# A change to a kernel

A Trainium2 kernel in raw Bass. Each change is traced through the code before it is run; then its result is given, and at the end why.

## The inputs

From the reference program:

~~~python
D_MODEL = 1024
BATCH = 1
SEQ = 256
DEPTH = 1
HEAD_DIM = D_MODEL // 16
N_FOX_HEADS = 8
N_MOBA_HEADS = 8
FOX_WIDTH = N_FOX_HEADS * HEAD_DIM
MOBA_WIDTH = N_MOBA_HEADS * HEAD_DIM
IN_COLS = 3 * FOX_WIDTH + N_FOX_HEADS + 3 * MOBA_WIDTH + 2 * D_MODEL
Q_BLOCK = 128
MOBA_BLOCK = 256
MOBA_TOPK = 3
MOBA_Q_CHUNK = 32
PEER_HEADS = 8
PEER_N_KEYS = 128
PEER_N_EXPERTS = PEER_N_KEYS * PEER_N_KEYS
PEER_TOPK = 16
PEER_QUERY_DIM = 256
PEER_HALF = PEER_QUERY_DIM // 2
PEER_TOKEN_CHUNK = 128
EPS = 1e-6
NEG = -1e30
kernel_name = "hybrid_fox_moba_peer_adaln_block"
_drawn_inputs = setup_inputs
def setup_inputs(seed: int = 0) -> dict:
    key = jax.random.key(seed)
    ks = jax.random.split(key, 20)
    D = D_MODEL
    nrm = lambda k, shape, s: jax.random.normal(k, shape, jnp.float32) * s
    return {
        "x": nrm(ks[0], (BATCH, SEQ, D), 1.0),
        "c": nrm(ks[1], (BATCH, D), 1.0),
        "w_ada": nrm(ks[2], (DEPTH, D, 6 * D), D ** -0.5),
        "b_ada": nrm(ks[3], (DEPTH, 6 * D), 0.02),
        "norm1_g": 1.0 + nrm(ks[4], (DEPTH, D), 0.05),
        "w_in": nrm(ks[5], (DEPTH, D, IN_COLS), D ** -0.5),
        "b_fgate": jnp.linspace(1.0, 4.0, N_FOX_HEADS, dtype=jnp.float32)[None, :] + nrm(ks[6], (DEPTH, N_FOX_HEADS), 0.1),
        "fox_q_g": 1.0 + nrm(ks[7], (DEPTH, HEAD_DIM), 0.05),
        "fox_k_g": 1.0 + nrm(ks[8], (DEPTH, HEAD_DIM), 0.05),
        "moba_q_g": 1.0 + nrm(ks[9], (DEPTH, HEAD_DIM), 0.05),
        "moba_k_g": 1.0 + nrm(ks[10], (DEPTH, HEAD_DIM), 0.05),
        "w_up_fox": nrm(ks[11], (DEPTH, FOX_WIDTH, D), FOX_WIDTH ** -0.5),
        "w_up_moba": nrm(ks[12], (DEPTH, MOBA_WIDTH, D), MOBA_WIDTH ** -0.5),
        "w_out": nrm(ks[13], (DEPTH, D, D), D ** -0.5),
        "norm2_g": 1.0 + nrm(ks[14], (DEPTH, D), 0.05),
        "w_peer_q": nrm(ks[15], (DEPTH, D, PEER_HEADS * PEER_QUERY_DIM), D ** -0.5),
        "peer_sub_keys": nrm(ks[16], (DEPTH, PEER_HEADS, 2, PEER_N_KEYS, PEER_HALF), PEER_HALF ** -0.5),
        "peer_u": nrm(ks[17], (DEPTH, PEER_N_EXPERTS, D), D ** -0.5),
        "peer_v": nrm(ks[18], (DEPTH, PEER_N_EXPERTS, D), (PEER_HEADS * PEER_TOPK) ** -0.5),
    }
def setup_inputs(seed=0):
    import zlib
    import numpy as np
    out = dict(_drawn_inputs(seed))
    spreads = {}
    factors = {'b_ada': 3.555,
     'norm1_g': 3.81,
     'fox_q_g': 8.0,
     'fox_k_g': 8.0,
     'moba_q_g': 8.0,
     'moba_k_g': 8.0,
     'norm2_g': 7.963}
    for name, (base, spread) in spreads.items():
        noise = np.random.default_rng([zlib.crc32(name.encode()), seed]).standard_normal(out[name].shape)
        drawn = base * np.exp(spread * noise) if base else spread * noise
        out[name] = jnp.asarray(drawn.astype(out[name].dtype))
    for name, factor in factors.items():
        out[name] = (out[name] * factor).astype(out[name].dtype)
    return out
~~~

## The kernel

This version passes the check below. Parts that the changes do not touch are left out, as marked.

~~~python
import math
from contextlib import ExitStack
import concourse.bass as bass
from concourse import mybir
F32 = mybir.dt.float32
F32R = mybir.dt.float32r
U32 = mybir.dt.uint32
I32 = mybir.dt.int32
ALU = mybir.AluOpType
ACT = mybir.ActivationFunctionType
AX_X = mybir.AxisListType.X
P = 128
EPS = 1e-6
NEG = -1e30
HD = 64
HEADS = 8
TOPK = 16
LISTS = 2 * HEADS
# ... lines 19 to 21 left out
NW = 4
NHI = 6
NLO = 4
ND = 8
# ... lines 26 to 28 left out
QK = (QA, KA, QB, KB)
NZ_QKV = 6
LAG = 2
HEAD_PAIRS = HEADS // 2
LOW_ROW = 32
NZ = 10
NGATE = NZ - NZ_QKV
ADA = 12
ADA_FIRST = 4
# ... lines 38 to 41 left out
ITEMS = [(t, g, p) for t in range(2) for g in range(2) for p in range(HEAD_PAIRS)]
ALL_STEPS = len(ITEMS) + LAG + 1
ADA_LATE = {3: 6, 6: 7, 10: 8, 14: 9}
GATE2 = (10, 11)
ADA_LATE_FIRST = min(ADA_LATE.values())
# ... lines 47 to 53 stand in the diff
ALONE = 4
Y_PARTS = [[slice(0, 512), slice(512, 1024)], [slice(0, 512), slice(512, 768), slice(768, 1024)]]
LAST_PART = (1, 2)
def y_parts_before(t):
    return sum(len(parts) for parts in Y_PARTS[:t])
# ... lines 59 to 69 left out
def plan_buffers():
    order, waiting = [], list(BUFFERS)
    fills, last, table = {}, {}, []
    for n in range(ROWS):
        while waiting and waiting[0][1] <= n:
            order.insert(0, waiting.pop(0)[0]) if n else order.append(waiting.pop(0)[0])
        name = order.pop(0)
        order.append(name)
        table.append((name, fills.get(name, 0), last.get(name)))
# ... lines 79 to 84 stand in the diff
    if t == 0 and m < 2:
        return [m]
    return [m - 1, m] if m % 2 == 1 else []
def z_order(tiles):
    items = []
    behind = []
    for c in range(NZ_QKV):
        items += [("z", c, t) for t in range(tiles)]
        if c - 1 in ADA_DURING:
            items.append(("ada", ADA_DURING[c - 1]))
        if c == QA:
            items.append("f")
        if c == KB:
            items.append("Fcol")
    return items
def query_items(t, m):
    return [("qp", t, m)] + [("sc", t, m)] * (len(scored(t, m)) > 0)
def psum_plan(tiles):
    items = [("xT", t, h) for t in range(tiles) for h in range(2)]
    items += z_order(tiles)
    for u in range(ALL_STEPS):
        for what, i in (("S", u), ("PT", u - LAG), ("y", u - LAG - 1)):
            if 0 <= i < len(ITEMS):
# ... lines 108 to 115 stand in the diff
    items += [("up", 1, 1, 0), ("up", 1, 0, 1), ("up", 1, 1, 1)]
    items += [("mixT", 1, 0), ("ada", GATE2[0]), ("mixT", 1, 1)]
    items += [("o", 1, q) for q in range(2)]
    items.append(("ada", GATE2[1]))
    later = [(SLOT["h2T1"], 0, [("h2T", 1, h) for h in range(2)])]
    for t in range(tiles):
        later += [(slot, 1, query_items(t, m)) for m, slot in enumerate(SLOT["queries"][t]) if slot is not None]
    for _, _, keys in sorted(later, key=lambda entry: entry[:2]):
        items += keys
    return {key: n for n, key in enumerate(items)}
def gate_blocks(u):
    return range(sum(GATE_STEP[:u]), sum(GATE_STEP[:u + 1]))
def block_kernel(nc, x, small, b_ada, b_fgate, norm2_g, ada_t, in_t, up_t, out_t, peer_t, keys_t, peer_uv, out):
    T, D = x.shape[1], x.shape[2]
    TILES = T // P
    KD = D // P
# ... lines 132 to 139 left out
    chunks = [("ada", n) for n in range(ADA_FIRST)]
# ... lines 141 to 143 left out
    chunk_no = {key: n for n, key in enumerate(chunks)}
    assert [chunk_no[key] % NW for key in (("up", 0), ("up", 1), ("out", 0), ("out", 1))] == [2, 3, 0, 1]
    table = plan_buffers()
    with ExitStack() as ctx:
        def sb(name, shape, dt=F32):
            return ctx.enter_context(nc.sbuf_tensor(name, shape, dt))
        def sem(name):
            return ctx.enter_context(nc.semaphore(name))
        ring = sb("ring", [P, NW, KD, 512])
        kz = sb("kz", [P, 2, HEAD_PAIRS, 2, T])
        v_sb = sb("v_sb", [P, TILES, 2, GW])
        with ExitStack() as first:
            def sb_first(name, shape):
                return first.enter_context(nc.sbuf_tensor(name, shape, F32R))
            hT_hi = sb_first("hT_hi", [P, KD, T])
            hT_lo = sb_first("hT_lo", [P, KD, T])
            w_hi = sb_first("w_hi", [P, NHI, 512])
            w_lo = sb_first("w_lo", [P, NLO, 512])
            sel = sb_first("sel", [P, HEADS, P])
        extra = sb("extra", [P, 2 * D])
        sc = sb("sc", [P, LISTS * P])
        tT = sb("tT", [P, TILES, KD, P])
        skT = sb("skT", [P, LISTS, P])
        diag = sb("diag", [P, ND, P])
        spare = sb("spare", [P, 2 * D])
        pads = diag[:, 0, 0:(KD + 1) * (2 * ADA_FIRST - 1)].rearrange("p (k c) -> p k c", k=KD + 1)
        mod_rows = diag[0:ADA_FIRST, 4:8, :].rearrange("p a n -> p (a n)")
        x_sb = sb("x_sb", [P, TILES, D])
        gates = sb("gates", [P, TILES, 4, 512])
        hT = gates[:, 0, :, :].rearrange("p a n -> p (a n)").rearrange("p (k t) -> p k t", t=T)
        h2 = gates[:, 0, :, :].rearrange("p a n -> p (a n)").rearrange("p (t d) -> p t d", t=TILES)
        rows = sb("rows", [P, 5, D])
        wide = rows[:, 3, :]
        score = sb("score", [P, NS, 2, T])
# ... lines 178 to 192 stand in the diff
        yT = sb("yT", [P, TILES, 2, 4, P])
        dist_i = yT[:, 0, 0, :, :].rearrange("p b n -> p (b n)")[:, 0:T].bitcast(I32)
        qp = sb("qp", [P, 2, 2, P])
        sm = sb("sm", [P, 140])
# ... lines 197 to 214 left out
        ss = sb("ss", [P, TILES * HEADS])
        sq4 = sb("sq4", [P, 4])
        root_of_one = sb("root_of_one", [P, 1])
        nrm = sb("nrm", [P, 4, TILES * HEADS])
# ... lines 219 to 255 left out
        halves = peer_uv.rearrange("r (a d) -> (r a) d", d=D)
# ... lines 257 to 270 left out
        s_chunk = [sem(f"chunk_landed{n}") for n in range(NW)]
        s_peer = [sem(f"query_weights_landed{n}") for n in range(4)]
        s_keys = sem("sub_keys_landed")
# ... lines 274 to 283 left out
        s_gate = sem("gate_product_ready")
# ... lines 285 to 294 left out
        s_var = sem("variance_ready")
        s_root = sem("root_ready")
# ... lines 297 to 305 left out
        s_norm2_row = sem("second_norm_factor_row_ready")
# ... lines 307 to 312 left out
        s_h_hi = sem("hT_hi_ready")
        s_h_lo = sem("hT_lo_ready")
        s_turned = sem("q_or_k_turned")
        s_turned_read = sem("q_or_k_in_sbuf")
# ... lines 317 to 322 stand in the diff
        s_warm = sem("root_of_one_ready")
        s_g0 = sem("top_scores_shifted")
        s_g1 = sem("top_scores_exp")
        s_eid = sem("expert_ids_ready")
# ... lines 327 to 339 left out
        def bank(key):
            if key in turned_no:
                n = turned_no[key] % 2
                return ps_y[:, n * 512:(n + 1) * 512]
            return banks[plan[key] % NB]
        def await_item(eng, key):
            if key in turned_no:
                eng.wait_ge(s_turned, turned_no[key] + 1)
            else:
                eng.wait_ge(s_item, plan[key] + 1)
        def read(ins, key):
            return ins.then_inc(s_turned_read if key in turned_no else s_bank[plan[key] % NB], 1)
        def await_read(eng, key):
            if key in turned_no:
                eng.wait_ge(s_turned_read, turned_no[key] + 1)
            else:
                eng.wait_ge(s_bank[plan[key] % NB], plan[key] // NB + 1)
        def await_chunk_read(eng, n):
# ... lines 358 to 362 left out
            elif m == QA:
                await_item(eng, ("z", QA, TILES - 1))
            else:
                eng.wait_ge(s_w_lo, (m + 1) * KD - PLAIN)
        def await_block(eng, j):
            n, k = j // KD, j % KD
            if k < KD - 1:
                eng.wait_ge(s_w_used, n * (KD - 1) + k + 1 - PLAIN)
            elif n < NZ_QKV:
                await_item(eng, ("z", n, TILES - 1))
            else:
                eng.wait_ge(s_gate, (n - NZ_QKV + 1) * TILES)
        def await_first_use(eng, name):
            if name in "VS":
                await_item(eng, ("qp", 1, 3))
            elif name == "E":
                await_item(eng, ("qp", 1, 5))
            elif name[0] == "K":
                await_item(eng, ("qp", 1, 7))
            elif name == "G":
                await_read(eng, ("up", 1, 1, 1))
            elif name in "WX":
                eng.wait_ge(s_h2, 2 * TILES)
            else:
                await_item(eng, {"0": ("o", 1, 0), "1": ("o", 1, 1), "2": ("up", 1, 1, 0), "3": ("up", 1, 1, 1)}[name[1]])
# ... lines 388 to 391 left out
        def _(sp):
            def chunk(n):
                what, m = chunks[n]
                if n >= NW:
                    await_chunk_read(sp, n - NW)
                dst = ring[:, n % NW, :, :]
                src = {"ada": ada_t, "z": in_t, "up": up_t, "out": out_t}[what][m]
                sp.dma_start(dst, src).then_inc(s_chunk[n % NW], 16)
            def peer_run(m, r):
                first, last = peer_from[m][r:r + 2]
                sp.dma_start(peer_runs[m][r], peer_t[m, :, first:last, :]).then_inc(s_peer[m], 16)
            sp.dma_start(sm[:], small).then_inc(s_small, 16)
            sp.dma_start(x_sb[:], x[0].rearrange("(t p) d -> p t d", p=P)).then_inc(s_x, 16)
            for n in range(ADA_FIRST - 1):
                chunk(n)
            n, part = ADA_FIRST - 1, KD // 2
            sp.dma_start(ring[:, n, 0:part, :], ada_t[n, :, 0:part, :]).then_inc(s_ada_half, 16)
            sp.dma_start(ring[:, n, part:KD, :], ada_t[n, :, part:KD, :]).then_inc(s_chunk[n], 16)
# ... lines 410 to 420 stand in the diff
            await_item(sp, ("y", 1, 1, HEAD_PAIRS - 1))
            for r in range(2):
                peer_run(1, r)
# ... lines 424 to 430 stand in the diff
            peer_run(3, 1)
            await_item(sp, ("qp", 1, 1))
            peer_run(3, 2)
            for t in range(TILES):
                for n, cut in enumerate(Y_PARTS[t]):
                    if (t, n) != LAST_PART:
                        sp.wait_ge(s_yrow, y_parts_before(t) + n + 1)
                        sp.dma_start(out[0, t * P:(t + 1) * P, cut], x_sb[:, t, cut]).then_inc(s_stored, 16)
            sp.wait_ge(s_stored, 16 * y_parts_before(TILES))
        @block.gpsimd
        def _(pool):
# ... lines 442 to 468 left out
            for n in range(ROWS):
# ... lines 470 to 480 left out
                if n >= ROWS - SPLIT:
                    late = n - ROWS + SPLIT
                    pool.wait_ge(s_late_id, 2)
                    pool.indirect_dma_start(
                        u_row(n), None, halves,
                        bass.IndirectOffsetOnAxis(ap=late_id[:, 0, late:late + 1], axis=0)).then_inc(s_uv[name], 16)
# ... lines 487 to 490 left out
            for late in range(SPLIT):
                pool.indirect_dma_start(
                    v_row(ROWS - SPLIT + late), None, halves,
                    bass.IndirectOffsetOnAxis(ap=late_id[:, 1, late:late + 1], axis=0)).then_inc(s_late_v[late], 16)
        @block.vector
        def _(dve):
            steps = [0]
            def link(ins):
                steps[0] += 1
                ins.then_inc(s_dve, 1)
                dve.wait_ge(s_dve, steps[0])
            roots = [0]
            def inverse_root(n, count):
                v, r, q, m = (nrm[:, j, 0:count] for j in range(4))
                roots[0] += 1
                dve.tensor_scalar(v, ss[:, 0:count], 1.0 / n, EPS, ALU.mult, ALU.add).then_inc(s_var, 1)
                dve.wait_ge(s_root, roots[0])
                link(dve.reciprocal(r, q))
                link(dve.tensor_tensor(m, r, r, ALU.mult))
                link(dve.tensor_tensor(m, m, v, ALU.mult))
                link(dve.tensor_scalar(m, m, -0.5, 1.5, ALU.mult, ALU.add))
                link(dve.tensor_tensor(v, r, m, ALU.mult))
            def partials(first, last):
                for j in range(first, last):
                    n, k = j // KD, j % KD
                    acc = ada_sums(n)
                    no = chunk_no["ada", n]
                    w = ring[:, no % NW, k, :]
                    if k == 0:
                        dve.wait_ge(s_chunk[no % NW], 16 * (no // NW + 1))
# ... lines 521 to 526 left out
            def low_parts(first, last):
                for j in range(first, min(last, NZ * KD)):
                    n, k = j // KD, j % KD
                    dve.wait_ge(s_w_hi, j + 1 - PLAIN)
                    if j >= PLAIN + NLO:
                        await_block(dve, j - NLO)
# ... lines 533 to 582 left out
            def h_low():
                for n in range(KD // 2):
                    cut = slice(2 * n, 2 * n + 2)
# ... lines 586 to 601 left out
            def forget_sums():
# ... lines 603 to 607 left out
                dve.tensor_tensor(F_parts[LOW_ROW:LOW_ROW + HEADS, :], a, F_parts[0:HEADS, :].bitcast(F32),
                                  ALU.subtract).then_inc(s_F_lo, 1)
            z_seen = [0]
            def norm_piece(c_, piece):
                first = QK.index(c_) * TILES
                if piece < TILES:
                    t = piece
                    dve.wait_ge(s_sq, TILES + first + t + 1)
# ... lines 616 to 619 left out
                elif piece <= 2 * TILES:
                    t = piece - TILES - 1
                    key = ("z", c_, t)
                    if z_seen[0] >= 2:
                        pc, pt = [(a, b) for a in QK for b in range(TILES)][z_seen[0] - 2]
                        await_item(dve, ("qkT", pc, pt))
# ... lines 626 to 632 left out
            for c_ in range(NZ_QKV):
# ... lines 634 to 651 left out
                if c_ == VB:
                    await_item(dve, "Fcol")
                    read(dve.tensor_copy(fcol[:].rearrange("p t h -> p (t h)"),
                                         bank("Fcol")[:, 0:TILES * HEADS]), "Fcol")
                    await_read(dve, "Fcol")
            def between(u):
# ... lines 658 to 660 left out
                first = ADA_LATE_FIRST * KD + sum(ADA_STEP[:u])
                partials(first, first + ADA_STEP[u])
            def attention():
                for u in range(ALL_STEPS):
                    if u < len(ITEMS):
# ... lines 666 to 668 left out
                        await_item(dve, key)
                        if u >= NS:
                            await_item(dve, ("PT",) + ITEMS[u - NS])
# ... lines 672 to 682 left out
                        await_read(dve, key)
                        dve.tensor_reduce(mx[:, g, 2 * p:2 * p + 2], score[:, u % NS, :, 0:nk], AX_X,
                                          ALU.min).then_inc(s_sc_max, 1)
                    if 1 <= u <= len(ITEMS):
                        t, g, p = ITEMS[u - 1]
                        dve.wait_ge(s_exp, u)
                        dve.reciprocal(rsum[:, g, 2 * p:2 * p + 2], rsum[:, g, 2 * p:2 * p + 2]).then_inc(s_inv, 1)
                    between(u)
            def norm2_scale():
                for n in (8, 9):
                    await_read(dve, ("ada", n))
                dve.wait_ge(s_g2, 16)
                dve.scalar_tensor_tensor(out=rows[:, 1, :], in0=rows[:, 1, :], scalar=1.0, in1=g2_row,
                                         op0=ALU.add, op1=ALU.mult).then_inc(s_norm2_row, 1)
                dve.wait_ge(s_norm2_row, 1)
            def up(t, c_, g):
                key = ("up", t, c_, g)
                cut = wide[:, c_ * 512:(c_ + 1) * 512]
                to = tmp[:, 0, :] if g else cut
                await_item(dve, key)
                dve.wait_ge(s_sigmoid, 4 * t + 2 * c_ + g + 1)
                if t and g == 0:
                    await_item(dve, ("mixT", t - 1, c_))
                read(dve.tensor_tensor(to, gates[:, t, 2 * g + c_, :], bank(key)[:], ALU.mult), key)
                await_read(dve, key)
# ... lines 708 to 735 stand in the diff
                    if half >= found:
                        for l in range(n):
                            ins = dve.max(values(l)[:, cut], scores(l))
                        link(ins)
                        for l in range(n):
                            ins = dve.max_index(indices(l)[:, cut], values(l)[:, cut], scores(l))
                        link(ins)
                    if half == 0:
                        for l in range(n):
                            ins = dve.match_replace(scores(l), values(l)[:, cut], scores(l), -3.0e38)
                        link(ins)
            def choose_first():
                await_read(dve, ("sc", 0, 0))
# ... lines 749 to 771 left out
                dve.scalar_tensor_tensor(out=eid[:, 0:EARLY], in0=pf[:, 0:EARLY], scalar=float(P),
                                         in1=pf[:, EARLY:2 * EARLY], op0=ALU.mult, op1=ALU.add).then_inc(s_eid, 1)
            def choose_keys(t, n):
                h, nh = GROUPS[t][n]
                await_read(dve, ("sc", t, h + nh - 1))
# ... lines 777 to 793 left out
            def choose_experts(t, n):
# ... lines 795 to 797 left out
                at = t * P + h * TOPK
                gt = g_sb[:, at:at + nk].rearrange("p (h k) -> p h k", k=TOPK)
                dve.tensor_tensor(gt, tp, tp[:, :, 0:1].to_broadcast([P, nh, TOPK]),
                                  ALU.subtract).then_inc(s_g0, 1)
# ... lines 802 to 822 left out
                dve.scalar_tensor_tensor(out=eid[:, at:at + nk][:, new], in0=m[:, new], scalar=float(P), in1=d[:, new],
                                         op0=ALU.mult, op1=ALU.add).then_inc(s_eid, nh)
# ... lines 825 to 834 left out
            def part_ids():
                dve.wait_ge(s_eid, NG + 1)
                for part in range(2):
                    dve.tensor_scalar(late_id[:, part, :], eid[:, ROWS - SPLIT:ROWS], 2.0, float(part),
                                      ALU.mult, ALU.add).then_inc(s_late_id, 1)
# ... lines 840 to 844 left out
            def dots(pair):
                for n in (2 * pair, 2 * pair + 1):
                    dve.wait_ge(s_uv[table[n][0]], 16 * (table[n][1] + 1))
                    at = n % (2 * TOPK)
                    dve.tensor_tensor_reduce(u_row(n), u_row(n), h2[:, n // P, :], 1.0, 0.0,
                                             ALU.mult, ALU.add, adot[:, at:at + 1]).then_inc(s_dot, 1)
            def finish(t):
                product = tmp[:].rearrange("p a n -> p (a n)")
                before = y_parts_before(t)
                for n, cut in enumerate(Y_PARTS[t]):
                    if t == 0 and n == 1:
                        dve.wait_ge(s_added, P)
                    else:
                        dve.wait_ge(s_y, t + min(n, 1) + 1)
                    dve.tensor_tensor(product[:, cut], ps_y[:, cut], rows[:, 4, cut], ALU.mult).then_inc(s_ytaken, 1)
                    dve.wait_ge(s_ytaken, before + n + 1)
# ... lines 861 to 873 stand in the diff
            for c_ in range(2):
                up(1, c_, 1)
            choose_keys(0, 0)
            choose_pairs(0, 0)
            choose_experts(0, 0)
            for half in range(2):
                lay(first_behind, half, lambda half=half: out_part(1, half))
            lay(first_behind, 1, lambda: norm2(1))
# ... lines 882 to 889 left out
        def _(act):
            rooted = [0]
            def root(count):
                rooted[0] += 1
                act.wait_ge(s_var, rooted[0])
                act.activation(nrm[:, 2, 0:count], nrm[:, 0, 0:count], ACT.Sqrt).then_inc(s_root, 1)
# ... lines 896 to 901 left out
            for t in range(TILES):
                squared = gates[:, 1, 2 * t:2 * t + 2, :].rearrange("p a n -> p (a n)")
                act.activation(squared, x_sb[:, t, :], ACT.Square, accum_out=ss[:, t:t + 1]).then_inc(s_sq, 1)
            root(TILES)
            act.wait_ge(s_zero_f, 2)
            act.activation(kz[:].rearrange("p g a j t -> p (g a j) t"),
                           fx[:, 0, :].unsqueeze(1).to_broadcast([P, 4 * HEAD_PAIRS, T]), ACT.Copy).then_inc(s_zero_k, 1)
            act.wait_ge(s_summed, ADA_FIRST)
            act.activation(mod_rows, ps_y[0:ADA_FIRST, 0:512], ACT.Copy).then_inc(s_mod_rows, 1)
# ... lines 911 to 919 left out
            def h_high():
                await_read(act, ("xT", 0, 1))
                await_read(act, ("xT", 1, 1))
                for n in range(KD // 2):
                    cut = slice(2 * n, 2 * n + 2)
                    act.activation(hT_hi[:, cut, :], hT[:, cut, :], ACT.Copy).then_inc(s_h_hi, 1)
            def round_weights(first, last):
                for j in range(first, min(last, NZ * KD)):
                    n, k = j // KD, j % KD
                    no = chunk_no["z", n]
                    if k == 0 or j == PLAIN:
                        act.wait_ge(s_chunk[no % NW], 16 * (no // NW + 1))
                    if j >= PLAIN + NHI:
                        await_block(act, j - NHI)
                    act.activation(w_hi[:, j % NHI, :], ring[:, no % NW, k, :], ACT.Copy).then_inc(s_w_hi, 1)
# ... lines 935 to 940 left out
            def forget_high():
                act.wait_ge(s_F, 1)
                act.activation(F_parts[0:HEADS, :], fx[0:HEADS, 1, :], ACT.Copy).then_inc(s_F_hi, 1)
            qk_items = [("z", a, b) for a in QK for b in range(TILES)]
            qk = 0
            def qk_out(c_, t):
                key = ("qkT", c_, t)
                await_item(act, key)
# ... lines 949 to 960 left out
            def row_out(n):
                key = ("ada", n)
                await_item(act, key)
                read(act.activation(ada_sums(n), bank(key)[:], ACT.Copy), key)
            for c_ in range(NZ_QKV):
# ... lines 966 to 981 left out
                for t in range(TILES):
                    key = ("z", c_, t)
                    await_item(act, key)
                    if c_ in QK:
                        if qk >= 2:
                            await_read(act, qk_items[qk - 2])
                        act.activation(tmp[:, qk % 2, :], bank(key)[:], ACT.Square).then_inc(s_sq, 1)
# ... lines 989 to 996 left out
            def between(u):
                for m in gates_done(u):
                    act.wait_ge(s_gate, m + 1)
                    act.activation(gates[:, m % TILES, m // TILES, :], ps_y[:, (m % 2) * 512:(m % 2 + 1) * 512],
                                   ACT.Copy).then_inc(s_gz, 1)
# ... lines 1002 to 1012 left out
            def attention():
                for u in range(ALL_STEPS):
# ... lines 1015 to 1030 left out
                    if 0 <= u - LAG < len(ITEMS):
# ... lines 1032 to 1034 left out
                        await_item(act, key)
                        read(act.activation(pT[:, i % 2, 0:t + 1, :, :].rearrange("p m j n -> p (m j n)"),
                                            bank(key)[:, 0:(t + 1) * 2 * P], ACT.Copy), key)
                    if 0 <= u - LAG - 1 < len(ITEMS):
                        t, g, p = ITEMS[u - LAG - 1]
                        key = ("y", t, g, p)
                        await_item(act, key)
                        for j in range(2):
                            rows_j = slice(HD * j, HD * (j + 1))
                            ins = act.activation(yT[rows_j, t, g, p, :], bank(key)[rows_j, j * P:(j + 1) * P], ACT.Copy)
                        read(ins, key)
                    between(u)
            def to_tT(t, name, h):
                key = (name, t, h)
                await_item(act, key)
# ... lines 1050 to 1061 stand in the diff
                act.activation(root_of_one[:], ones[:, 0:1], ACT.Sqrt).then_inc(s_warm, 1)
            def queries(t, m):
                key = ("qp", t, m)
                await_item(act, key)
                read(act.activation(qp[:, m % 2, :, :],
                                    bank(key)[:, 0:2 * P].rearrange("p (a n) -> p a n", n=P), ACT.Copy), key)
                if scored(t, m):
                    key = ("sc", t, m)
                    first, width = scored(t, m)[0], 2 * P * len(scored(t, m))
                    at = sc_list(t, 2 * first)
                    await_item(act, key)
# ... lines 1073 to 1086 left out
            def weights_of(rows_):
                first, count = rows_[0], len(rows_)
                at = first % (2 * TOPK)
                some = slice(first % TOPK, first % TOPK + count)
                act.wait_ge(s_dot, first + count)
                act.activation(gel[:, some], adot[:, at:at + count], ACT.Gelu_apprx_tanh).then_inc(s_gelu, 1)
# ... lines 1093 to 1120 left out
            for h in range(2):
                lay(behind, SLOT["h2T1"], lambda h=h: to_tT(1, "h2T", h))
            for t in range(TILES):
                for m, slot in enumerate(SLOT["queries"][t]):
                    if slot is not None:
                        lay(behind, slot, lambda t=t, m=m: queries(t, m))
# ... lines 1127 to 1139 stand in the diff
                to_tT(0, "h2T", h)
            queries(0, 0)
            for h in range(2):
                to_tT(1, "mixT", h)
            choice(0, 0)
# ... lines 1145 to 1148 left out
            cut = Y_PARTS[t][n]
            act.wait_ge(s_yrow, y_parts_before(TILES))
            act.dma_start(out[0, t * P:(t + 1) * P, cut], x_sb[:, t, cut]).then_inc(s_stored, 16)
        @block.tensor
        def _(pe):
            def fill(key):
                n = plan[key]
                if n >= NB:
                    pe.wait_ge(s_bank[n % NB], n // NB)
                return banks[n % NB]
            def done(ins):
                return ins.then_inc(s_item, 1)
            def chunk(key):
                n = chunk_no[key]
                pe.wait_ge(s_chunk[n % NW], 16 * (n // NW + 1))
                return ring[:, n % NW, :, :]
# ... lines 1165 to 1172 left out
            def ada_first(n):
                to = ps_y[0:ADA_FIRST, 0:512]
                mine = slice(ADA_FIRST - 1 - n, 2 * ADA_FIRST - 1 - n)
                pe.wait_ge(s_ada_half if n == ADA_FIRST - 1 else s_chunk[n], 16)
                for k in ADA_PE[n]:
                    if n == ADA_FIRST - 1 and k >= KD // 2:
                        pe.wait_ge(s_chunk[n], 16)
                    pe.matmul(to, pads[:, k, mine], ring[:, n, k, :], start=(n == 0 and k == ADA_PE[0][0]), stop=False)
                pe.wait_ge(s_acc, n + 1)
                pe.matmul(to, pads[:, KD, mine], sums_first[:, n % 2, :], start=False,
                          stop=(n == ADA_FIRST - 1)).then_inc(s_summed, 1)
# ... lines 1184 to 1197 left out
            def h_ready(t, k):
                if k % 4 == 3:
                    await_read(pe, ("xT", t, k // 4))
                else:
                    pe.wait_ge((s_h, s_h1)[t], k // 4 * 3 + k % 4 + 1)
            def fast_block(j, spots, ready):
# ... lines 1204 to 1206 left out
                hi, lo = w_hi[:, j % NHI, :], w_lo[:, j % NLO, :]
                pe.wait_ge(s_w_lo, j + 1 - PLAIN)
                for t, spot in enumerate(spots):
                    at = slice(t * P, (t + 1) * P)
# ... lines 1211 to 1217 left out
            def turn_qk(c_):
                for t in range(TILES):
                    key = ("qkT", c_, t)
                    await_read(pe, ("z", c_, t))
# ... lines 1222 to 1271 left out
            def attention():
                for u in range(ALL_STEPS):
                    if u < len(ITEMS):
                        t, g, p = ITEMS[u]
                        nk = (t + 1) * P
                        if t == 0 and p == 0:
                            for n in range(TILES):
                                await_read(pe, ("qkT", (QA, QB)[g], n))
                                await_read(pe, ("qkT", (KA, KB)[g], n))
                                await_read(pe, ("z", (VA, VB)[g], n))
# ... lines 1282 to 1291 left out
                    if 0 <= u - LAG < len(ITEMS):
# ... lines 1293 to 1296 left out
                        for m in range(t + 1):
                            for j in range(2):
                                at = (2 * m + j) * P
                                ins = pe.transpose(b[:, at:at + P], score[:, i % NS, j, m * P:(m + 1) * P], ident[:])
                        done(ins)
                    if 0 <= u - LAG - 1 < len(ITEMS):
                        i = u - LAG - 1
                        t, g, p = ITEMS[i]
                        b = fill(("y", t, g, p))
                        await_read(pe, ("PT", t, g, p))
                        for m in range(t + 1):
                            ins = pe.matmul(b[:, 0:2 * P], v_sb[:, m, g, p * P:(p + 1) * P],
                                            pT[:, i % 2, m, :, :].rearrange("p j n -> p (j n)"),
                                            start=(m == 0), stop=(m == t))
                        done(ins)
                    between(u)
            def turn_wide(t, h):
                pe.wait_ge(s_xn, TILES + 2 * t + h + 1)
                turn(("mixT", t, h), [wide[:, (4 * h + j) * P:(4 * h + j + 1) * P] for j in range(4)])
            def up(t, c_, g, first=0, last=4):
                await_read(pe, ("y", t, 0, 3))
                await_read(pe, ("y", t, 1, 3))
                w = chunk(("up", g)).rearrange("p (k a) n -> p k (a n)", a=2)
                key = ("up", t, c_, g)
                b = bank(key) if first else fill(key)
                for k in range(first, last):
                    ins = pe.matmul(b[:], yT[:, t, g, k, :], w[:, k, c_ * 512:(c_ + 1) * 512],
# ... lines 1324 to 1342 stand in the diff
                    turn(("h2T", t, h), [h2[:, t, (4 * h + j) * P:(4 * h + j + 1) * P] for j in range(4)])
            def queries(t, m):
                pe.wait_ge(s_peer[m // 2], 16 * len(peer_runs[m // 2]))
                b = fill(("qp", t, m))
                for j in range(2):
                    at = m % 2 * 256 + j * P
                    for k in range(KD):
                        if k % 4 == 0:
                            await_read(pe, ("h2T", t, k // 4))
                        ins = pe.matmul(b[:, j * P:(j + 1) * P], peer_block(m // 2, k)[:, at:at + P], tT[:, t, k, :],
                                        start=(k == 0), stop=(k == KD - 1))
                done(ins)
                if scored(t, m):
                    b = fill(("sc", t, m))
                    pe.wait_ge(s_keys, 16)
                    for m_ in scored(t, m):
                        await_read(pe, ("qp", t, m_))
# ... lines 1360 to 1370 left out
            def add_rows(pair):
                for n in (2 * pair, 2 * pair + 1):
                    first, last = n % P == 0, n % P == P - 1
# ... lines 1374 to 1379 left out
            def add_last_rows():
                for cut in Y_PARTS[0]:
                    for n in range(ROWS - SPLIT, ROWS):
                        late = n - ROWS + SPLIT
                        if cut.start == 0:
                            pe.wait_ge(s_diag, n + 1)
                            pe.wait_ge(s_late_v[late], 16)
                        ins = pe.matmul(ps_y[:, cut], diag[:, n % ND, :], v_row(n)[:, cut],
                                        start=False, stop=n == ROWS - 1)
                    ins.then_inc(s_y, 1)
            attention()
            for n in range(3):
# ... lines 1392 to 1416 stand in the diff
                    stage()
                if pair == HEADS * PAIRS:
                    pe.wait_ge(s_ytaken, 2)
                if pair < NG * PAIRS - SPLIT // 2:
                    add_rows(pair)
            add_last_rows()
_INS = ["x", "small", "b_ada", "b_fgate", "norm2_g", "ada_t", "in_t", "up_t", "out_t", "peer_t", "keys_t", "peer_uv"]
def kernel(**inputs):
# ... lines 1425 to 1436 left out
    at = [0, 1024, 512] + [f_at + 8 + n * 512 for n in range(7)]
# ... lines 1438 to 1463 left out
~~~

## The check

Each version is built for the chip and then run in the instruction-level simulator with its race detector on. The run must end, and the outputs must be finite and agree with the reference within bounds. A version can fail by a data race, a semaphore race, a deadlock, NaN or inf, wrong values, a read of memory that it has not written, or a refusal by the build. The simulator fills memory that was never written with NaN and refuses most reads of bytes that still belong to an earlier tile. The race detector takes semaphore waits and drains, with what follows from them, as order. Queue order serves between TensorE's matmuls and transposes, except in the row-tile case below; on another engine it does not order a compute instruction's write after an earlier compute instruction's read, whatever the distance. It also counts as data races, when nothing orders them, two engines on one PSUM bank and 32-partition quadrant, reads included; two matmuls from different row tiles of one tiling mode into one bank and quadrant; and two Pool instructions in which different Q7 cores both read or both write the same 16 partitions, the cores being counted from each operand's start partition. A wait on an engine's compute instruction covers its earlier compute instructions. Most reads of SBUF or PSUM bytes last written under another tensor's name are refused, padding included.

## Change 1, to the kernel above

~~~diff
--- before.py
+++ after.py
@@ -47,7 +47,10 @@
 ADA_STEP = (3, 3, 3, 2, 3, 2, 2, 2, 2, 2, 2, 2, 2, 3, 2, 2, 2, 2, 7)
 GATE_STEP = (2, 2, 2, 2, 2, 3, 3, 2, 2, 1, 1, 2, 1, 1, 1, 2, 2, 1, 0)
 PAIRS = TOPK // 2
-OUT_WIDTH = (256, 512)
+OUT_PARTS = (((0, 512), (512, 256), (768, 256)), ((0, 512), (512, 512)))
+OUT_BLOCKS = [(n, k) for half in range(2) for n in range(2) for k in range(4 * half, 4 * half + 4)]
+NO = 6
+O_AHEAD = 4
 EARLY = 8
 ROWS = 2 * HEADS * TOPK
 SPLIT = 2
@@ -79,6 +82,11 @@
         fills[name] = fills.get(name, 0) + 1
         last[name] = n
     return table
+def out_parts_before(t):
+    return sum(len(parts) for parts in OUT_PARTS[:t])
+def out_columns(t, q):
+    first, width = OUT_PARTS[t][q]
+    return slice(first, first + width)
 def lay(behind, slot, stage):
     behind.setdefault(slot, []).append(stage)
 def scored(t, m):
@@ -108,8 +116,8 @@
                 items.append((what,) + ITEMS[i])
         if u in ADA_LATE:
             items.append(("ada", ADA_LATE[u]))
-    items += [("up", 0, 0, 0), ("up", 0, 0, 1), ("up", 0, 1, 0), ("mixT", 0, 0), ("up", 0, 1, 1), ("mixT", 0, 1)]
-    items += [("o", 0, q) for q in range(4)]
+    items += [("up", 0, 0, 0), ("up", 0, 0, 1), ("up", 0, 1, 0), ("mixT", 0, 0), ("up", 0, 1, 1), ("o", 0, 0)]
+    items += [("mixT", 0, 1), ("o", 0, 1), ("o", 0, 2)]
     items.append(("up", 1, 0, 0))
     items += [("h2T", 0, h) for h in range(2)]
     items += query_items(0, 0)
@@ -178,15 +186,23 @@
         pT = spare[:, D:2 * D].rearrange("p (i m j n) -> p i m j n", i=2, m=TILES, j=2)
         qT = x_sb[:].rearrange("p t d -> p (t d)").rearrange("p (g a t) -> p g a t", g=2, t=T)
         tmp = sb("tmp", [P, 2, 512])
-        g2_row = extra[:, 0:D]
         xn_row1 = extra[:, 0:D]
         flat = score[:, 0:2, :, :].rearrange("p i a n -> p (i a n)")
+        g2_row = flat[:, 0:D]
         qn = flat.rearrange("p (a n) -> p a n", n=512)
         sums_first = flat.rearrange("p (a n) -> p a n", a=2)
         cand = flat[:, 0:2 * NCAND].rearrange("p (h n) -> p h n", h=2)
         i16f = flat[:, 256:256 + 4 * TOPK].rearrange("p (l k) -> p l k", k=TOPK)
         pw = flat[:, 512:512 + 8 * TOPK].bitcast(U32)
         pf = flat[:, 640:640 + 4 * TOPK]
+        hi_blocks = hT_hi[:].rearrange("p k t -> p (k t)").rearrange("p (s n) -> p s n", n=512)
+        lo_blocks = hT_lo[:].rearrange("p k t -> p (k t)").rearrange("p (s n) -> p s n", n=512)
+        mix_hi = w_hi[:, 0:2, :].rearrange("p a n -> p (a n)").rearrange("p (k n) -> p k n", n=P)
+        mix_lo = w_hi[:, 2:4, :].rearrange("p a n -> p (a n)").rearrange("p (k n) -> p k n", n=P)
+        def out_hi(i):
+            return hi_blocks[:, i % NO, :] if i % NO < 4 else w_hi[:, i % NO, :]
+        def out_lo(i):
+            return lo_blocks[:, i % NO, :] if i % NO < 4 else w_lo[:, i % NO - 4, :]
         def ada_sums(n):
             r, h = MOD_ROW[(n - ADA_FIRST) // 2], n % 2
             return rows[:, r, h * HALF:(h + 1) * HALF]
@@ -317,6 +333,10 @@
         s_w_hi = sem("weights_hi_ready")
         s_w_lo = sem("weights_lo_ready")
         s_w_used = sem("weight_block_multiplied")
+        s_o_hi = sem("output_weights_hi_ready")
+        s_o_lo = sem("output_weights_lo_ready")
+        s_o_used = sem("output_weights_multiplied")
+        s_mix_hi = sem("mixed_half_hi_ready")
         s_x1 = sem("x1_ready")
         s_sq4 = sem("x1_squares_summed")
         s_h2 = sem("h2_half_ready")
@@ -410,11 +430,11 @@
             sp.wait_ge(s_zero, 2)
             for r, at in zip(MOD_ROW, (2, 3, 4, 5)):
                 sp.dma_start(rows[0:1, r, :], b_ada[0:1, at * D:(at + 1) * D]).then_inc(s_bias, 16)
-            for n in range(ADA_FIRST, len(chunks)):
+            for n in range(ADA_FIRST, len(chunks) - 1):
                 chunk(n)
-            await_block(sp, NZ * KD - 1)
+            await_item(sp, ("PT",) + ITEMS[-1])
             sp.dma_start(g2_row, norm2_g[0].partition_broadcast(P)).then_inc(s_g2, 16)
-            sp.dma_start(skT[:], keys_t).then_inc(s_keys, 16)
+            chunk(len(chunks) - 1)
             await_item(sp, ("S", 1, 1, HEAD_PAIRS - 1))
             sp.dma_start(x_sb[:], x[0].rearrange("(t p) d -> p t d", p=P)).then_inc(s_x, 16)
             peer_run(0, 0)
@@ -424,7 +444,8 @@
             await_item(sp, ("up", 0, 1, 1))
             for r in range(1, 4):
                 peer_run(2, r)
-            sp.wait_ge(s_norm2_row, 1)
+            await_item(sp, ("o", 0, len(OUT_PARTS[0]) - 1))
+            sp.dma_start(skT[:], keys_t).then_inc(s_keys, 16)
             peer_run(2, 0)
             peer_run(3, 0)
             await_item(sp, ("up", 1, 1, 1))
@@ -708,28 +729,57 @@
                 if g:
                     dve.tensor_tensor(cut, cut, to, ALU.add).then_inc(s_xn, 1)
                     dve.wait_ge(s_xn, TILES + t * 2 + c_ + 1)
-            def out_part(t, q):
+            def low_out(first, last):
+                for i in range(first, last):
+                    n, k = OUT_BLOCKS[i]
+                    dve.wait_ge(s_o_hi, i + 1)
+                    dve.tensor_tensor(out_lo(i), ring[:, chunk_no["out", n] % NW, k, :], out_hi(i).bitcast(F32),
+                                      ALU.subtract).then_inc(s_o_lo, 1)
+            def low_mix(h):
+                key = ("mixT", 0, h)
+                some = slice(4 * h, 4 * h + 4)
+                dve.wait_ge(s_mix_hi, h + 1)
+                read(dve.tensor_tensor(mix_lo[:, some, :], bank(key)[:].rearrange("p (a n) -> p a n", n=P),
+                                       mix_hi[:, some, :].bitcast(F32), ALU.subtract), key)
+            def out_sum(t, q):
                 key = ("o", t, q)
-                width = OUT_WIDTH[t]
-                cut = slice(q * width, (q + 1) * width)
+                cut = out_columns(t, q)
+                width = OUT_PARTS[t][q][1]
                 product = tmp[:, q % 2, 0:width]
                 await_item(dve, key)
                 dve.wait_ge(s_x, 32)
                 read(dve.tensor_tensor(product, bank(key)[:, 0:width], rows[:, 0, cut], ALU.mult), key)
                 await_read(dve, key)
                 dve.tensor_tensor(x_sb[:, t, cut], x_sb[:, t, cut], product, ALU.add).then_inc(s_x1, 1)
-                dve.wait_ge(s_x1, t * 4 + q + 1)
+                dve.wait_ge(s_x1, out_parts_before(t) + q + 1)
+            def gained(t, q):
+                cut = out_columns(t, q)
                 link(dve.tensor_tensor(h2[:, t, cut], x_sb[:, t, cut], rows[:, 1, cut], ALU.mult))
-            def norm2(t):
-                parts = D // OUT_WIDTH[t]
-                dve.wait_ge(s_sq4, t * 4 + parts)
+            def norm2(t, late=()):
+                parts = len(OUT_PARTS[t])
+                v, r, q, m = (nrm[:, j, 0:1] for j in range(4))
+                dve.wait_ge(s_sq4, out_parts_before(t) + parts)
                 link(dve.tensor_reduce(ss[:, 0:1], sq4[:, 0:parts], AX_X, ALU.add))
-                inverse_root(D, 1)
+                roots[0] += 1
+                dve.tensor_scalar(v, ss[:, 0:1], 1.0 / D, EPS, ALU.mult, ALU.add).then_inc(s_var, 1)
+                for part in late[:1]:
+                    gained(t, part)
+                dve.wait_ge(s_root, roots[0])
+                link(dve.reciprocal(r, q))
+                link(dve.scalar_tensor_tensor(out=m, in0=r, scalar=v, in1=r, op0=ALU.mult, op1=ALU.mult))
+                link(dve.tensor_scalar(m, m, -0.5, 1.5, ALU.mult, ALU.add))
+                link(dve.tensor_tensor(v, r, m, ALU.mult))
                 for h in range(2):
                     cut = slice(h * HALF, (h + 1) * HALF)
+                    if h == 1:
+                        for part in late[1:]:
+                            gained(t, part)
                     dve.scalar_tensor_tensor(out=h2[:, t, cut], in0=h2[:, t, cut], scalar=nrm[:, 0, 0:1],
                                              in1=rows[:, 2, cut], op0=ALU.mult, op1=ALU.add).then_inc(s_h2, 1)
                 dve.wait_ge(s_h2, 2 * t + 2)
+            def out_part(t, q):
+                out_sum(t, q)
+                gained(t, q)
             def top16(values, indices, scores, n, found=0):
                 for half in range(2):
                     cut = slice(8 * half, 8 * half + 8)
@@ -861,13 +911,22 @@
                     dve.tensor_tensor(x_sb[:, t, cut], x_sb[:, t, cut], product[:, cut], ALU.add).then_inc(s_yrow, 1)
                 dve.wait_ge(s_yrow, y_parts_before(t + 1))
             attention()
-            for c_ in range(2):
-                for g in range(2):
-                    up(0, c_, g)
+            up(0, 0, 0)
+            low_out(0, 3)
+            up(0, 0, 1)
+            low_out(3, 4)
             norm2_scale()
-            for n in range(4):
-                out_part(0, n)
-            norm2(0)
+            up(0, 1, 0)
+            low_mix(0)
+            low_out(4, NO)
+            up(0, 1, 1)
+            low_out(NO, NO + O_AHEAD)
+            low_mix(1)
+            low_out(NO + O_AHEAD, len(OUT_BLOCKS))
+            for q in range(3):
+                out_sum(0, q)
+            gained(0, 0)
+            norm2(0, (1, 2))
             up(1, 0, 0)
             choose_first()
             up(1, 1, 0)
@@ -1050,12 +1109,12 @@
                 read(act.activation(tT[:, t, 4 * h:4 * h + 4, :],
                                     bank(key)[:].rearrange("p (a n) -> p a n", n=P), ACT.Copy), key)
             def squares(t, n):
-                act.wait_ge(s_x1, 4 * t + n + 1)
+                act.wait_ge(s_x1, out_parts_before(t) + n + 1)
                 if t:
                     act.wait_ge(s_h2, 2)
-                    act.wait_ge(s_sq4, 4 + n)
-                cut = slice(n * OUT_WIDTH[t], (n + 1) * OUT_WIDTH[t])
-                squared = diag[:, 4:8, :] if t else diag[:, 2 * n:2 * n + 2, :]
+                    act.wait_ge(s_sq4, out_parts_before(t) + n)
+                cut = out_columns(t, n)
+                squared = diag[:, 4:8, :] if t else diag[:, cut.start // P:cut.stop // P, :]
                 act.activation(squared.rearrange("p a n -> p (a n)"), x_sb[:, t, cut], ACT.Square,
                                accum_out=sq4[:, n:n + 1]).then_inc(s_sq4, 1)
             def warm_root():
@@ -1127,13 +1186,30 @@
             def run(slot):
                 for stage in behind.get(slot, ()):
                     stage()
+            def round_out(first, last):
+                for i in range(first, last):
+                    n, k = OUT_BLOCKS[i]
+                    no = chunk_no["out", n]
+                    act.wait_ge(s_chunk[no % NW], 16 * (no // NW + 1))
+                    if i >= NO:
+                        act.wait_ge(s_o_used, i - NO + 1)
+                    act.activation(out_hi(i), ring[:, no % NW, k, :], ACT.Copy).then_inc(s_o_hi, 1)
+            def high_mix(h):
+                key = ("mixT", 0, h)
+                await_item(act, key)
+                act.activation(mix_hi[:, 4 * h:4 * h + 4, :], bank(key)[:].rearrange("p (a n) -> p a n", n=P),
+                               ACT.Copy).then_inc(s_mix_hi, 1)
             attention()
             sigmoids(0)
+            act.wait_ge(s_gate, NGATE * TILES)
+            round_out(0, 4)
             sigmoids(1)
-            for h in range(2):
-                to_tT(0, "mixT", h)
+            high_mix(0)
+            round_out(4, NO + O_AHEAD)
+            high_mix(1)
+            round_out(NO + O_AHEAD, len(OUT_BLOCKS))
             warm_root()
-            for n in range(4):
+            for n in range(len(OUT_PARTS[0])):
                 squares(0, n)
             root(1)
             for h in range(2):
@@ -1324,19 +1400,41 @@
                                     start=(k == 0), stop=(k == 3))
                 if last == 4:
                     done(ins)
-            def out_part(t, q, halves=(0, 1)):
-                width = OUT_WIDTH[t]
-                w = chunk(("out", q * width // 512))
-                at = q * width % 512
-                key = ("o", t, q)
-                for half in halves:
-                    b = bank(key) if half else fill(key)
-                    await_read(pe, ("mixT", t, half))
-                    for k in range(4 * half, 4 * half + 4):
-                        ins = pe.matmul(b[:, 0:width], tT[:, t, k, :], w[:, k, at:at + width],
-                                        start=(k == 0), stop=(k == KD - 1))
-                if 1 in halves:
+            def out_products(i, q):
+                n, k = OUT_BLOCKS[i]
+                first, width = OUT_PARTS[0][q]
+                cut = slice(first % 512, first % 512 + width)
+                key = ("o", 0, q)
+                b = bank(key) if k else fill(key)
+                await_read(pe, ("mixT", 0, k // 4))
+                pe.wait_ge(s_o_lo, i + 1)
+                hi, lo = out_hi(i)[:, cut], out_lo(i)[:, cut]
+                pe.matmul(b[:, 0:width], mix_hi[:, k, :], hi, start=(k == 0), stop=False)
+                pe.matmul(b[:, 0:width], mix_lo[:, k, :], hi, start=False, stop=False)
+                return pe.matmul(b[:, 0:width], mix_hi[:, k, :], lo, start=False, stop=(k == KD - 1))
+            def out_first():
+                for i in range(4):
+                    out_products(i, 0).then_inc(s_o_used, 1)
+                turn_wide(0, 1)
+                for i in range(4, 8):
+                    out_products(i, 1)
+                    out_products(i, 2).then_inc(s_o_used, 1)
+                for i in range(8, 11):
+                    out_products(i, 0).then_inc(s_o_used, 1)
+                done(out_products(11, 0))
+                for q in range(1, 3):
+                    for i in range(12, 16):
+                        ins = out_products(i, q)
                     done(ins)
+            def out_part(q):
+                w = chunk(("out", q))
+                key = ("o", 1, q)
+                b = fill(key)
+                for k in range(KD):
+                    if k % 4 == 0:
+                        await_read(pe, ("mixT", 1, k // 4))
+                    ins = pe.matmul(b[:], tT[:, 1, k, :], w[:, k, :], start=(k == 0), stop=(k == KD - 1))
+                done(ins)
             def turn_h2(t):
                 for h in range(2):
                     pe.wait_ge(s_h2, 2 * t + h + 1)
@@ -1392,25 +1490,18 @@
                 up(0, n // 2, n % 2)
             turn_wide(0, 0)
             up(0, 1, 1)
-            for n in range(2):
-                out_part(0, n, (0,))
-            turn_wide(0, 1)
-            for n in range(2, 4):
-                out_part(0, n, (0,))
-            for n in range(4):
-                out_part(0, n, (1,))
+            out_first()
             up(1, 0, 0)
-            up(1, 1, 0, last=1)
             turn_h2(0)
             queries(0, 0)
-            up(1, 1, 0, first=1)
+            up(1, 1, 0)
             for c_ in range(2):
                 up(1, c_, 1)
             turn_wide(1, 0)
             ada_row(GATE2[0])
             turn_wide(1, 1)
             for n in range(2):
-                out_part(1, n)
+                out_part(n)
             ada_row(GATE2[1])
             for pair in range(NG * PAIRS):
                 for stage in behind.get(pair, ()):
~~~

### Trace

1. The hunks in order.
 - Constants: `OUT_PARTS` gives tile 0 widths 512, 256, 256 and tile 1 widths 512, 512. `OUT_BLOCKS` has 16 (n, k) pairs; `NO` = 6 and `O_AHEAD` = 4.
 - Helpers: `out_parts_before` and `out_columns`.
 - `psum_plan`: `("o", 0, 0)` goes before `("mixT", 0, 1)`, followed by `("o", 0, 1)` and `("o", 0, 2)`. The fourth `o` item goes.
 - Views: `g2_row` moves from `extra` to `flat` (score slots 0 and 1). New views over `hT_hi`, `hT_lo`, `w_hi`, `w_lo`.
 - Semaphores: four new ones.
 - SP: the last chunk, `g2_row` and `skT` loads move.
 - DVE: `low_out`, `low_mix`, `out_sum`, `gained`, and `norm2` opened up.
 - DVE main order is interleaved with these.
 - ACT: `squares` uses the new cuts; `round_out` and `high_mix` replace `to_tT(0, "mixT", h)`.
 - PE: `out_products`, `out_first` and a new `out_part(q)`; the main order changes.

2. `OUT_BLOCKS` by hand: i 0..3 is n=0, k 0..3; i 4..7 is n=1, k 0..3; i 8..11 is n=0, k 4..7; i 12..15 is n=1, k 4..7. Part q=0 therefore takes i 0..3 and 8..11, and q=1, 2 take 4..7 and 12..15. The widths and `first % 512` give 0:512, 0:256, 256:512, which cover the columns.

3. Does the memory under the revived names hold? The `first` stack is 8+8+12+8+4 KiB per partition, and is closed before `extra`, `sc`, `tT`, `skT`, `diag` and `spare` are made. If the allocator reuses it in order, `hT_hi` lies under `extra`, `hT_lo` under `sc`, w_hi slots 0..3 under `tT`, and w_hi slots 4, 5 with w_lo slots 0, 1 under `skT`. `g2_row` leaves `extra`, and `keys_t` is loaded only after `await_item(sp, ("o", 0, len(OUT_PARTS[0]) - 1))`, so the printed movers leave those bytes free. Each block is written by `round_out` or `low_out` under the name that is read. Other users of `extra` or `sc` are in lines left out.

4. Is `g2_row` in `flat` written too early? `await_item(sp, ("PT",) + ITEMS[-1])` is the transpose that reads the last score; earlier transposes come before it on the PE queue, and the vector and scalar work on a score precedes its transpose. DVE reads `g2_row` after `wait_ge(s_g2, 16)`. This closes for the printed accesses.

5. Are w_hi and w_lo slots free when rounded? ACT does `act.wait_ge(s_gate, NGATE * TILES)` = 8 before `round_out(0, 4)`, which covers the final gate products. DVE writes lows only after `s_o_hi`, so it inherits that wait.

6. Ring reuse: `round_out` for i=6 waits `s_o_used >= 1`, for i=9 it waits 4. PE raises 1..4 from `out_products(i, 0)` for i 0..3. For i=10 it waits 5, for i=15 it waits 10; PE raises 5..8 at i 4..7 and 9..11 at i 8..10. The numbers fit, provided PE gets that far. DVE rewriting a low slot follows the same wait through `s_o_hi`.

7. Now the item counter. `done` is `ins.then_inc(s_item, 1)`: one counter for all items. `await_item` waits `s_item >= plan[key] + 1`. So the plan must list items in the order in which PE executes `done`, not in the order of `fill`. The version before agrees: there `out_part(0, 0, (0,))` filled `o` 0 before `turn_wide(0, 1)`, yet the plan had `("mixT", 0, 1)` ahead of all `o` items, since `done` came only in the second half. Likewise `up(1, 1, 0, last=1)` filled early and was planned at its completion.

8. Question: does the new plan keep that order? Call N the index of `("o", 0, 0)`. Then `("mixT", 0, 1)` is N+1, `("o", 0, 1)` N+2 and `("o", 0, 2)` N+3. PE after `up(0, 1, 1)` has made N completions, so `s_item` = N. In `out_first`:
 - i 0..3 on q=0 raise only `s_o_used`; `s_item` stays N.
 - `turn_wide(0, 1)` completes mixT 1. The body of `turn` is left out, but one completion per key is what every other `turn` consumer needs; `s_item` = N+1.
 - i 4..7 on q=1, 2 raise only `s_o_used`; k is 0..3, so `await_read(pe, ("mixT", 0, k // 4))` concerns half 0 and passes.
 - i=8, q=0 has k=4 and waits for the read of `("mixT", 0, 1)`.
 - `done(out_products(11, 0))` would raise N+2, but lies after i=8.

9. Who reads `("mixT", 0, 1)`? Only `low_mix(1)` on DVE, with `read(dve.tensor_tensor(mix_lo...), key)`. It first waits `dve.wait_ge(s_mix_hi, h + 1)`, that is 2. The second `s_mix_hi` increment is in `high_mix(1)` on ACT, behind `await_item(act, key)` for `("mixT", 0, 1)`: `s_item >= N+2`.

10. The circle: ACT waits for `s_item` N+2; the only instruction that can give it is `done` at i=11 on PE; PE stands at i=8 waiting for DVE's read; DVE waits for `s_mix_hi` 2 from ACT. No other engine increments `s_item`. Had this call of `turn` given no completion, the count would be lower still, with the same stop. Could `("mixT", 0, 1)` be in `turned_no` and use `s_turned` instead? Those names are for `q_or_k_turned`, while `turned_no` itself is left out; the printed `qkT` items are also absent from `z_order`, whereas mixT items are in the plan, so the mixT key goes by the plan.

11. Can the engines reach this point? ACT's `high_mix(0)` waits for mixT 0, planned and completed before `up(0, 1, 1)`, so it passes. `round_out(4, 10)` needs `s_o_used` up to 4, raised by i 0..3, whose lows 1..4 come from `low_out(0, 3)` and `low_out(3, 4)`. PE's i 4..7 need `s_o_lo` 5..8 from `low_out(4, NO)` and `low_out(NO, NO + O_AHEAD)`, both before `low_mix(1)`. So all three engines arrive and stop.

12. Does an early pass harm anything first? `out_sum(0, 0)` waits only for N+1, which mixT 1 would satisfy, so it could read a half-summed bank. DVE stands at `low_mix(1)` ahead of it, so that read is never issued.

13. Remaining places, briefly. The new `scalar_tensor_tensor` in `norm2` has v as a [P, 1] scalar and is legal, since the Trainium skill lets the Vector engine read such operands. `s_x1` counts, 3 before tile 1, agree with `squares`. In `norm2`, `late[:1]` gains q=1 and `late[1:]` gains q=2, so h=0 reads only columns 0:512.

14. Weighing: the only fault found is the plan order of `o` 0 and mixT 1, which stops ACT, PE and DVE on every schedule before any output is stored. No earlier race shows in the printed lines. The forecast is a deadlock.

Verdict before the run: it deadlocks (chance of passing: 4 in 100).

### Result

The version deadlocked.

~~~text
DeadlockException: Deadlock detected!
simulate(): machine quiescent with 13 timeline(s) still parked — deadlock:
  Core 0: ACT waits for PE, PE waits for ACT.
  Core 0: ACT is stuck at I-3738 (Activation, kernel.py:1200): psum_item_ready (Sem128) is 78 and must be >= 79. PE I-6303 (Matmult, kernel.py:1414) would add 1, but comes 15 instructions after I-6285, where PE is stuck; 41 more instructions would add to it.
  Core 0: PE is stuck at I-6285 (EventSemaphore, just before kernel.py:1412): bank_read0 (Sem129) is 13 and must be >= 14. ACT I-3771 (Activation, kernel.py:1125) would add 1, but comes 21 instructions after I-3738, where ACT is stuck; 6 more instructions would add to it.
[cut]
~~~

## Trying a fix

Steps 8 to 10 found this. ACT's 79 against 78 on `psum_item_ready` gives `("mixT", 0, 1)` plan index 78, behind `("o", 0, 0)`; PE's `bank_read0` wait for 14 is that tile's `await_read`. The plan must follow `done` order; PE cannot finish `o` 0 first.

~~~diff
--- before.py
+++ after.py
@@ -117,6 +117,6 @@
         if u in ADA_LATE:
             items.append(("ada", ADA_LATE[u]))
-    items += [("up", 0, 0, 0), ("up", 0, 0, 1), ("up", 0, 1, 0), ("mixT", 0, 0), ("up", 0, 1, 1), ("o", 0, 0)]
-    items += [("mixT", 0, 1), ("o", 0, 1), ("o", 0, 2)]
+    items += [("up", 0, 0, 0), ("up", 0, 0, 1), ("up", 0, 1, 0), ("mixT", 0, 0), ("up", 0, 1, 1), ("mixT", 0, 1)]
+    items += [("o", 0, q) for q in range(len(OUT_PARTS[0]))]
     items.append(("up", 1, 0, 0))
     items += [("h2T", 0, h) for h in range(2)]
~~~

`("mixT", 0, 1)` becomes index 77, so ACT's wait is for 78, which the turn already supplies; `o` 0, 1 and 2 then complete in plan order. `o` 0 and mixT 1 exchange banks, and each `fill` still waits for an item read earlier. `s_o_used` reaches 11 where block 15 needs 10. The risk lies behind the stop: reuse of `extra`, `sc`, `tT` and `skT` bytes in left-out lines. Passing is likelier than not. Chance of passing: 77 in 100.

The patched version passed the check.

The pass confirms that the plan order was the fault and that nothing behind the stop fails the check. The patch cures it by plan indices alone: no wait is added, and of change 1 only the place of `o` 0 ahead of mixT 1 in the plan is taken back, so that the two exchange indices and banks. The forecast's doubt over bytes in left-out lines was a guess, and the pass shows no failure from it. The patched version was not run on a chip.

## Why change 1 failed

The rule comes from the code: `done` adds 1 to one counter and `await_item` waits for `plan[key] + 1`, so the plan has to follow PE's completions, not its fills. Before change 1 the plan named both mixT halves ahead of every `o` item, which protected these lines although `o` was filled early.

On a chip (not run) the same unsatisfiable waits would hang; the Trainium skill's page on debugging hangs names such waits among the usual causes.

The trace in hindsight. The forecast of a deadlock was right. Steps 7 and 8 decided it, with N = 77. Step 9 is false in "Only `low_mix(1)` on DVE": `high_mix(1)` reads that bank too; only the signalled read is `low_mix`'s. Step 10's "the only instruction that can give it" holds: from 78 only the next completion, I-6303, gives 79, and the 41 more that the message counts come later. The left-out body of `turn` and the left-out `turned_no` were doubts; 78 on `psum_item_ready` and the waits on it settle both. Step 3 rests on an allocator guess; the patched version's pass agrees with it but does not show the layout. Step 12's early `out_sum(0, 0)` is gone in the patched version, where it waits for 79.

To carry over. Where one counter serves all items and a wait is for the plan index plus 1, check, when the plan or the instructions are reordered, that the plan follows the order of the completing instructions, not that of the fills, above all when an accumulation stays open across another item.
